# Prologue, retention and conv-norm scheduling: engine choice for weight splits, Toeplitz table set-up, activation order and a halved layernorm multiply

A Trainium2 kernel in raw Bass, reviewed for correctness before it was run.

## The reference

~~~python
import jax, jax.numpy as jnp
from jax import lax
import numpy as np
D_MODEL = 1024
BATCH = 1
SEQ = 256
DEPTH = 1
D_MIX = D_MODEL
D_CONV = D_MIX // 2
D_RET = D_MIX - D_CONV
N_RET_HEADS = 4
RET_HEAD_DIM = D_RET // N_RET_HEADS
CONV_WIDTH = 31
CHUNK = 128
D_FF = ((8 * D_MODEL // 3 + 255) // 256) * 256
D_PLE = 256
ROPE_BASE = 10000.0
EPS = 1e-6
D_IN = 2 * D_CONV + 4 * D_RET
def rmsnorm(x, w):
    xf = x.astype(jnp.float32)
    y = xf * lax.rsqrt(jnp.mean(xf * xf, axis=-1, keepdims=True) + EPS)
    return (y * w.astype(jnp.float32)).astype(x.dtype)
def layernorm(x, w, b):
    xf = x.astype(jnp.float32)
    mu = jnp.mean(xf, axis=-1, keepdims=True)
    var = jnp.mean(jnp.square(xf - mu), axis=-1, keepdims=True)
    y = (xf - mu) * lax.rsqrt(var + EPS)
    return (y * w.astype(jnp.float32) + b.astype(jnp.float32)).astype(x.dtype)
def rotary(t, pos):
    half = t.shape[-1] // 2
    freqs = ROPE_BASE ** (-jnp.arange(half, dtype=jnp.float32) / half)
    ang = pos[:, None] * freqs[None, :]
    cos = jnp.cos(ang)[None, :, None, :]
    sin = jnp.sin(ang)[None, :, None, :]
    t1, t2 = t[..., :half], t[..., half:]
    return jnp.concatenate([t1 * cos - t2 * sin, t1 * sin + t2 * cos], axis=-1)
def conformer_conv(u_a, u_b, dw_w, dw_b, ln_w, ln_b):
    u = u_a * jax.nn.sigmoid(u_b)
    y = lax.conv_general_dilated(
        u, dw_w[:, None, :].astype(u.dtype), window_strides=(1,),
        padding=[(CONV_WIDTH - 1, 0)],
        dimension_numbers=("NWC", "WIO", "NWC"),
        feature_group_count=D_CONV)
    y = y + dw_b
    y = layernorm(y, ln_w, ln_b)
    return jax.nn.silu(y)
def chunkwise_retention(q, k, v):
    b, s, h, dh = q.shape
    nc = s // CHUNK
    log_g = jnp.log(1.0 - 2.0 ** (-5.0 - jnp.arange(h, dtype=jnp.float32)))
    idx = jnp.arange(CHUNK, dtype=jnp.float32)
    rel = idx[:, None] - idx[None, :]
    decay_in = jnp.where(rel >= 0, jnp.exp(log_g[:, None, None] * jnp.maximum(rel, 0.0)), 0.0)
    q_decay = jnp.exp(log_g[:, None] * (idx + 1.0))[None, :, :, None]
    k_decay = jnp.exp(log_g[:, None] * (CHUNK - 1.0 - idx))[None, :, :, None]
    chunk_decay = jnp.exp(log_g * CHUNK)[None, :, None, None]
    def to_chunks(t):
        return t.reshape(b, nc, CHUNK, h, dh).transpose(1, 0, 3, 2, 4)
    def step(state, qkv):
        qc, kc, vc = qkv
        scores = jnp.einsum("bhid,bhjd->bhij", qc, kc) * decay_in[None]
        inner = jnp.einsum("bhij,bhjd->bhid", scores, vc)
        cross = jnp.einsum("bhid,bhde->bhie", qc, state) * q_decay
        new_state = state * chunk_decay + jnp.einsum("bhjd,bhje->bhde", kc * k_decay, vc)
        return new_state, inner + cross
    state0 = jnp.zeros((b, h, dh, dh), jnp.float32)
    _, out = lax.scan(step, state0, (to_chunks(q), to_chunks(k), to_chunks(v)))
    return out.transpose(1, 0, 3, 2, 4).reshape(b, s, h, dh)
def retention_group(hq, hk, hv, hg):
    b, s, _ = hq.shape
    shp = (b, s, N_RET_HEADS, RET_HEAD_DIM)
    pos = jnp.arange(s, dtype=jnp.float32)
    q = rotary(hq.reshape(shp).astype(jnp.float32), pos)
    k = rotary(hk.reshape(shp).astype(jnp.float32), pos) * (RET_HEAD_DIM ** -0.5)
    v = hv.reshape(shp).astype(jnp.float32)
    o = chunkwise_retention(q, k, v)
    o = o * lax.rsqrt(jnp.mean(o * o, axis=-1, keepdims=True) + EPS)
    o = o.reshape(b, s, D_RET).astype(hg.dtype)
    return jax.nn.silu(hg) * o
def first_inputs(seed: int = 0) -> dict:
    key = jax.random.key(seed)
    ks = jax.random.split(key, 20)
    f32 = jnp.float32
    def nrm(k, shape, scale):
        return jax.random.normal(k, shape, f32) * scale
    def gain(k, shape):
        return 1.0 + 0.01 * jax.random.normal(k, shape, f32)
    L = DEPTH
    return {
        "x": nrm(ks[0], (BATCH, SEQ, D_MODEL), 1.0),
        "p": nrm(ks[1], (DEPTH, BATCH, SEQ, D_PLE), 1.0),
        "mix_pre_norm": gain(ks[2], (L, D_MODEL)),
        "w_in": nrm(ks[3], (L, D_MODEL, D_IN), D_MODEL ** -0.5),
        "conv_dw_w": nrm(ks[4], (L, CONV_WIDTH, D_CONV), CONV_WIDTH ** -0.5),
        "conv_dw_b": nrm(ks[5], (L, D_CONV), 0.01),
        "conv_ln_w": gain(ks[6], (L, D_CONV)),
        "conv_ln_b": nrm(ks[7], (L, D_CONV), 0.01),
        "w_out": nrm(ks[8], (L, D_MIX, D_MODEL), D_MIX ** -0.5),
        "mix_post_norm": gain(ks[9], (L, D_MODEL)),
        "ffn_pre_norm": gain(ks[10], (L, D_MODEL)),
        "w_ffn_gate": nrm(ks[11], (L, D_MODEL, D_FF), D_MODEL ** -0.5),
        "w_ffn_up": nrm(ks[12], (L, D_MODEL, D_FF), D_MODEL ** -0.5),
        "w_ffn_down": nrm(ks[13], (L, D_FF, D_MODEL), D_FF ** -0.5),
        "ffn_post_norm": gain(ks[14], (L, D_MODEL)),
        "w_ple_gate": nrm(ks[15], (L, D_MODEL, D_MODEL), D_MODEL ** -0.5),
        "w_ple_proj": nrm(ks[16], (L, D_PLE, D_MODEL), D_PLE ** -0.5),
        "ple_post_norm": gain(ks[17], (L, D_MODEL)),
    }
def first_block(x, p, mix_pre_norm, w_in, conv_dw_w, conv_dw_b, conv_ln_w, conv_ln_b,
              w_out, mix_post_norm, ffn_pre_norm, w_ffn_gate, w_ffn_up, w_ffn_down,
              ffn_post_norm, w_ple_gate, w_ple_proj, ple_post_norm):
    for i in range(DEPTH):
        h = rmsnorm(x, mix_pre_norm[i])
        u = h @ w_in[i]
        c0, c1 = D_CONV, 2 * D_CONV
        u_a, u_b = u[..., :c0], u[..., c0:c1]
        hq = u[..., c1:c1 + D_RET]
        hk = u[..., c1 + D_RET:c1 + 2 * D_RET]
        hv = u[..., c1 + 2 * D_RET:c1 + 3 * D_RET]
        hg = u[..., c1 + 3 * D_RET:]
        y_conv = conformer_conv(u_a, u_b, conv_dw_w[i], conv_dw_b[i], conv_ln_w[i], conv_ln_b[i])
        y_ret = retention_group(hq, hk, hv, hg)
        y = jnp.concatenate([y_conv, y_ret], axis=-1) @ w_out[i]
        x = x + rmsnorm(y, mix_post_norm[i])
        h = rmsnorm(x, ffn_pre_norm[i])
        f = (jax.nn.silu(h @ w_ffn_gate[i]) * (h @ w_ffn_up[i])) @ w_ffn_down[i]
        x = x + rmsnorm(f, ffn_post_norm[i])
        e = jax.nn.sigmoid(x @ w_ple_gate[i]) * (p[i].astype(x.dtype) @ w_ple_proj[i])
        x = x + rmsnorm(e, ple_post_norm[i])
    return x
GRID_W = 64
MEM_LEN = 256
HG_HEADS = 8
HG_DIM = 128
HG_WIDTH = HG_HEADS * HG_DIM
HG_CHUNK = 64
NA_HEADS = 8
NA_DIM = 64
NA_WIDTH = NA_HEADS * NA_DIM
NA_KH = 8
NA_KW = 16
CA_HEADS = 4
CA_DIM = 128
CA_WIDTH = CA_HEADS * CA_DIM
N_BRANCH = 3
D_FF_2 = 2816
CONV_W = 3
F_FLOOR = 1e-12
MASK_NEG = -1e30
IN_SIZES = (HG_WIDTH,) * 5 + (NA_WIDTH,) * 3 + (CA_WIDTH,) + (D_MODEL,) * N_BRANCH
IN_COLS = sum(IN_SIZES)
def rmsnorm_2(x, g):
    xf = x.astype(jnp.float32)
    y = xf * lax.rsqrt(jnp.mean(xf * xf, axis=-1, keepdims=True) + EPS)
    return (y * g.astype(jnp.float32)).astype(x.dtype)
def to_heads(a, n):
    b, t, w = a.shape
    return a.reshape(b, t, n, w // n).transpose(0, 2, 1, 3)
def split_cols(a):
    return jnp.split(a, np.cumsum(IN_SIZES)[:-1].tolist(), axis=-1)
def gla_chunk_scan(q, k, v, log_f):
    b, h, t, dk = q.shape
    dv = v.shape[-1]
    n = t // HG_CHUNK
    def chunks(a):
        return jnp.moveaxis(a.reshape(b, h, n, HG_CHUNK, a.shape[-1]), 2, 0)
    tri = jnp.tril(jnp.ones((HG_CHUNK, HG_CHUNK), dtype=bool))[:, :, None]
    def step(S, inp):
        qc, kc, vc, gc = inp
        cum = jnp.cumsum(gc, axis=2)
        diff = cum[:, :, :, None, :] - cum[:, :, None, :, :]
        decay = jnp.where(tri, jnp.exp(jnp.where(tri, diff, 0.0)), 0.0)
        scores = jnp.einsum('bhtk,bhsk,bhtsk->bhts', qc, kc, decay)
        o = jnp.einsum('bhts,bhsv->bhtv', scores, vc) + jnp.einsum('bhtk,bhkv->bhtv', qc * jnp.exp(cum), S)
        last = cum[:, :, -1:, :]
        S = jnp.exp(last[:, :, 0, :, None]) * S + jnp.einsum('bhsk,bhsv->bhkv', kc * jnp.exp(last - cum), vc)
        return S, o
    S0 = jnp.zeros((b, h, dk, dv), q.dtype)
    _, o = lax.scan(step, S0, (chunks(q), chunks(k), chunks(v), chunks(log_f)))
    return jnp.moveaxis(o, 0, 2).reshape(b, h, t, dv)
def hgrn2_branch(zq, zi, zf_fwd, zf_bwd, zg, lb, gnorm, w_o):
    f32 = jnp.float32
    dt = zq.dtype
    b, t = zq.shape[:2]
    q = to_heads(jax.nn.silu(zq.astype(f32)) * HG_DIM ** -0.5, HG_HEADS)
    v = to_heads(zi.astype(f32), HG_HEADS)
    def one_direction(zf, lb_d, reverse):
        zf = zf.astype(f32)
        f = lb_d + (1.0 - lb_d) * jax.nn.sigmoid(zf)
        log_f = jnp.log(jnp.maximum(f, F_FLOOR))
        k = (1.0 - lb_d) * jax.nn.sigmoid(-zf)
        ins = (q, to_heads(k, HG_HEADS), v, to_heads(log_f, HG_HEADS))
        if reverse:
            ins = tuple(jnp.flip(a, axis=2) for a in ins)
            return jnp.flip(gla_chunk_scan(*ins), axis=2)
        return gla_chunk_scan(*ins)
    o = one_direction(zf_fwd, lb[0], False) + one_direction(zf_bwd, lb[1], True)
    o = rmsnorm_2(o.transpose(0, 2, 1, 3), gnorm)
    gate = jax.nn.silu(zg.astype(f32)).reshape(o.shape)
    o = (o * gate).reshape(b, t, HG_WIDTH).astype(dt)
    return o @ w_o
def neighbourhood_attention(zq, zk, zv, rpb, w_o):
    b, t, _ = zq.shape
    rows = t // GRID_W
    kh = min(NA_KH, rows)
    r = np.arange(rows)
    row_idx = np.clip(r - kh // 2, 0, rows - kh)[:, None] + np.arange(kh)[None, :]
    c = np.arange(GRID_W)
    col_start = np.clip(c - NA_KW // 2, 0, GRID_W - NA_KW)
    col_mask = (c[None, :] >= col_start[:, None]) & (c[None, :] < col_start[:, None] + NA_KW)
    dr = row_idx - r[:, None] + (NA_KH - 1)
    dc = np.clip(c[None, :] - c[:, None], -(NA_KW - 1), NA_KW - 1) + (NA_KW - 1)
    bias = rpb[:, dr[:, None, :, None], dc[None, :, None, :]]
    def grid(a):
        return a.reshape(b, rows, GRID_W, NA_HEADS, NA_DIM)
    q = grid(zq) * NA_DIM ** -0.5
    k = grid(zk)[:, row_idx]
    v = grid(zv)[:, row_idx]
    s = jnp.einsum('brqhd,brkwhd->bhrqkw', q, k).astype(jnp.float32) + bias.astype(jnp.float32)
    s = jnp.where(col_mask[:, None, :], s, MASK_NEG)
    p = jax.nn.softmax(s.reshape(b, NA_HEADS, rows, GRID_W, kh * GRID_W), axis=-1)
    p = p.reshape(s.shape).astype(zv.dtype)
    o = jnp.einsum('bhrqkw,brkwhd->brqhd', p, v).reshape(b, t, NA_WIDTH)
    return o @ w_o
def memory_cross_attention(zq, mem_n, w_kv, w_o):
    b, t, _ = zq.shape
    m = mem_n.shape[1]
    q = zq.reshape(b, t, CA_HEADS, CA_DIM) * CA_DIM ** -0.5
    kv = (mem_n @ w_kv).reshape(b, m, 2, CA_HEADS, CA_DIM)
    s = jnp.einsum('bthd,bmhd->bhtm', q, kv[:, :, 0]).astype(jnp.float32)
    p = jax.nn.softmax(s, axis=-1).astype(zq.dtype)
    o = jnp.einsum('bhtm,bmhd->bthd', p, kv[:, :, 1]).reshape(b, t, CA_WIDTH)
    return o @ w_o
def conv_ffn(h, w_up, conv_w, conv_b, w_down):
    t = h.shape[1]
    u = h @ w_up
    up = jnp.pad(u, ((0, 0), (CONV_W // 2, CONV_W // 2), (0, 0)))
    u = sum(up[:, j:j + t] * conv_w[j] for j in range(CONV_W)) + conv_b
    a, g = jnp.split(u, 2, axis=-1)
    return (jax.nn.gelu(a) * g) @ w_down
def second_inputs(seed: int = 0) -> dict:
    key = jax.random.key(seed)
    ks = jax.random.split(key, 19)
    def nrm(k, shape, scale):
        return jax.random.normal(k, shape, jnp.float32) * scale
    return {
        'x': nrm(ks[0], (BATCH, SEQ, D_MODEL), 1.0),
        'mem': nrm(ks[1], (BATCH, MEM_LEN, D_MODEL), 1.0),
        'norm_mix': 1.0 + nrm(ks[2], (DEPTH, D_MODEL), 0.02),
        'w_in': nrm(ks[3], (DEPTH, D_MODEL, IN_COLS), D_MODEL ** -0.5),
        'hg_lb_logits': nrm(ks[4], (DEPTH, 2, HG_WIDTH), 1.0),
        'hg_gnorm': 1.0 + nrm(ks[5], (DEPTH, HG_DIM), 0.02),
        'w_hg_o': nrm(ks[6], (DEPTH, HG_WIDTH, D_MODEL), HG_WIDTH ** -0.5),
        'na_rpb': nrm(ks[7], (DEPTH, NA_HEADS, 2 * NA_KH - 1, 2 * NA_KW - 1), 0.1),
        'w_na_o': nrm(ks[8], (DEPTH, NA_WIDTH, D_MODEL), NA_WIDTH ** -0.5),
        'mem_norm': 1.0 + nrm(ks[9], (D_MODEL,), 0.02),
        'w_mem_kv': nrm(ks[10], (DEPTH, D_MODEL, 2 * CA_WIDTH), D_MODEL ** -0.5),
        'w_ca_o': nrm(ks[11], (DEPTH, CA_WIDTH, D_MODEL), CA_WIDTH ** -0.5),
        'w_out': nrm(ks[12], (DEPTH, D_MODEL, D_MODEL), D_MODEL ** -0.5),
        'norm_ffn': 1.0 + nrm(ks[13], (DEPTH, D_MODEL), 0.02),
        'w_up': nrm(ks[14], (DEPTH, D_MODEL, 2 * D_FF_2), D_MODEL ** -0.5),
        'conv_w': nrm(ks[15], (DEPTH, CONV_W, 2 * D_FF_2), CONV_W ** -0.5),
        'conv_b': nrm(ks[16], (DEPTH, 2 * D_FF_2), 0.01),
        'w_down': nrm(ks[17], (DEPTH, D_FF_2, D_MODEL), D_FF_2 ** -0.5),
        'norm_final': 1.0 + nrm(ks[18], (D_MODEL,), 0.02),
    }
def second_block(x, mem, norm_mix, w_in, hg_lb_logits, hg_gnorm, w_hg_o, na_rpb, w_na_o, mem_norm,
              w_mem_kv, w_ca_o, w_out, norm_ffn, w_up, conv_w, conv_b, w_down, norm_final):
    p_lb = jax.nn.softmax(hg_lb_logits.astype(jnp.float32), axis=0)
    lower_bounds = jnp.clip(jnp.cumsum(p_lb, axis=0) - p_lb[0], 0.0, 1.0)
    mem_n = rmsnorm_2(mem, mem_norm)
    for l in range(DEPTH):
        h = rmsnorm_2(x, norm_mix[l])
        (hq, hi, hff, hfb, hg, nq, nk, nv, cq, g_hg, g_na, g_ca) = split_cols(h @ w_in[l])
        y_hg = hgrn2_branch(hq, hi, hff, hfb, hg, lower_bounds[l], hg_gnorm[l], w_hg_o[l])
        y_na = neighbourhood_attention(nq, nk, nv, na_rpb[l], w_na_o[l])
        y_ca = memory_cross_attention(cq, mem_n, w_mem_kv[l], w_ca_o[l])
        merged = jax.nn.sigmoid(g_hg) * y_hg + jax.nn.sigmoid(g_na) * y_na + jax.nn.sigmoid(g_ca) * y_ca
        x = x + merged @ w_out[l]
        x = x + conv_ffn(rmsnorm_2(x, norm_ffn[l]), w_up[l], conv_w[l], conv_b[l], w_down[l])
    return rmsnorm_2(x, norm_final)
def setup_inputs(seed=0):
    out = dict(first_inputs(seed))
    for name, value in second_inputs(seed + 1).items():
        if name != "x":
            out[name + "_2"] = value
    return out
def reference(
    x, p, mix_pre_norm, w_in, conv_dw_w, conv_dw_b, conv_ln_w, conv_ln_b, w_out, mix_post_norm,
    ffn_pre_norm, w_ffn_gate, w_ffn_up, w_ffn_down, ffn_post_norm, w_ple_gate, w_ple_proj,
    ple_post_norm, mem_2, norm_mix_2, w_in_2, hg_lb_logits_2, hg_gnorm_2, w_hg_o_2, na_rpb_2,
    w_na_o_2, mem_norm_2, w_mem_kv_2, w_ca_o_2, w_out_2, norm_ffn_2, w_up_2, conv_w_2, conv_b_2,
    w_down_2, norm_final_2,
):
    x = first_block(
        x, p, mix_pre_norm, w_in, conv_dw_w, conv_dw_b, conv_ln_w, conv_ln_b, w_out,
        mix_post_norm, ffn_pre_norm, w_ffn_gate, w_ffn_up, w_ffn_down, ffn_post_norm,
        w_ple_gate, w_ple_proj, ple_post_norm,
    )
    return second_block(
        x, mem_2, norm_mix_2, w_in_2, hg_lb_logits_2, hg_gnorm_2, w_hg_o_2, na_rpb_2, w_na_o_2,
        mem_norm_2, w_mem_kv_2, w_ca_o_2, w_out_2, norm_ffn_2, w_up_2, conv_w_2, conv_b_2,
        w_down_2, norm_final_2,
    )
_drawn_inputs = setup_inputs
def setup_inputs(seed=0):
    import zlib
    import numpy as np
    out = dict(_drawn_inputs(seed))
    spreads = {}
    factors = {'mix_pre_norm': 4.206,
     'conv_dw_b': 4.367,
     'conv_ln_w': 7.924,
     'conv_ln_b': 8.0,
     'mix_post_norm': 7.139,
     'ffn_pre_norm': 7.204,
     'ffn_post_norm': 8.0,
     'ple_post_norm': 27.666,
     'norm_mix_2': 8.0,
     'hg_gnorm_2': 8.0,
     'na_rpb_2': 33.574,
     'mem_norm_2': 21.428,
     'norm_ffn_2': 19.438,
     'conv_b_2': 39.753,
     'norm_final_2': 21.562}
    for name, (base, spread) in spreads.items():
        noise = np.random.default_rng([zlib.crc32(name.encode()), seed]).standard_normal(out[name].shape)
        drawn = base * np.exp(spread * noise) if base else spread * noise
        out[name] = __import__('jax').numpy.asarray(drawn.astype(out[name].dtype))
    for name, factor in factors.items():
        out[name] = (out[name] * factor).astype(out[name].dtype)
    return out
~~~

## The kernel before

This version passed the check below.

Parts that the change does not touch are left out, as marked.

~~~python
from contextlib import ExitStack
import numpy as np
import concourse.bass as bass
from concourse import mybir
P = 128
D = 1024
S = 256
KT = D // P
DC = 512
DFF = 2816
FT = DFF // P
CW = 31
EPS = 1e-6
HG = 8
NA = 8
CA = 4
RET = 4
RAW = 3
UNITS = 4
UB = 8
SBUF_WORDS = 52912
PJ = 3
ALU = mybir.AluOpType
ACT = mybir.ActivationFunctionType
F32 = mybir.dt.float32
R32 = mybir.dt.float32r
I32 = mybir.dt.int32
AX = mybir.AxisListType
STAGES = [
    ("conv", 4, 16, "dve"), ("qk", 4, 16, "act"), ("v", 2, 16, "act"), ("g", 2, 16, "act"),
    ("memk", 2, 16, "act"), ("wout", 4, 16, "act"), ("memv", 2, 16, "act"),
    ("ff", 22, 16, "dve"), ("down", 4, 2 * FT, "act"), ("ple", 4, 16, "dve"),
    ("hff", 4, 16, "act"), ("hfb", 4, 16, "act"), ("hq", 4, 16, "act"), ("hi", 4, 16, "act"),
    ("hg", 4, 16, "act"), ("nq", 2, 16, "act"), ("nk", 2, 16, "act"), ("nv", 2, 16, "act"), ("cq", 2, 16, "act"),
    ("mhg", 8, 16, "dve"), ("mca", 8, 12, "dve"), ("mna", 8, 12, "dve"),
    ("wout2", 4, 16, "dve"), ("up", 22, 16, "dve"), ("down2", 4, 2 * FT, "dve"),
]
FILLS = [(name, j, nb, who) for name, n, nb, who in STAGES for j in range(n)]
INDEX = {(name, j): n for n, (name, j, _, _) in enumerate(FILLS)}
FIRST_BLOCK = [sum(f[2] for f in FILLS[:n]) for n in range(len(FILLS) + 1)]
NBLOCKS = FIRST_BLOCK[-1]
NSLOTS = NBLOCKS // 16
NUNITS = NBLOCKS // UB
TOKEN_STAGES = ("v", "memv", "hi", "nv")
_ENDS = sorted({FIRST_BLOCK[n + 1] for n in range(len(FILLS))} | {UB * (u + 1) for u in range(NUNITS)})
STEP = {end: n + 1 for n, end in enumerate(_ENDS)}
def fill_step(n):
    return STEP[FIRST_BLOCK[n + 1]]
def unit_step(u):
    return STEP[UB * (u + 1)]
_BUSY = [(INDEX[("hq", 0)], INDEX[("cq", 1)])]
_POOL_ONLY = [(INDEX[("conv", 0)], INDEX[("wout", 0)]), (INDEX[("mhg", 0)], INDEX[("mhg", 1)]),
              (INDEX[("mca", 0)], INDEX[("mna", 7)])]
def _within(u, ranges):
    return any(FIRST_BLOCK[a] <= UB * u < FIRST_BLOCK[b + 1] for a, b in ranges)
def _lo_engine(u):
    if _within(u, _POOL_ONLY):
        return "pool"
    busy = _within(u, _BUSY)
    return "dve" if u % 4 == 0 or (u % 4 == 2 and not busy) else "pool"
LO_ENGINE = [_lo_engine(u) for u in range(NUNITS)]
STATS = [("mix_pre", 2), ("mem", 2), ("ln_mean", 0), ("ln_var", 1),
         ("mix_post", 4), ("ffn_pre", 4), ("ffn_post", 4), ("ple_post", 4), ("mix2", 4),
         ("ffn2", 4), ("final", 4)]
STAT = {name: n for n, (name, _) in enumerate(STATS)}
ROOTS = [name for name, _ in STATS if name != "ln_mean"]
SQ_BEFORE = {name: sum(c for _, c in STATS[:n]) for n, (name, _) in enumerate(STATS)}
VEC_SIZES = [("mix_pre", 8), ("dw_w", 4 * CW), ("dw_b", 4), ("ln_w", 4), ("ln_b", 4), ("mix_post", 8),
             ("ffn_pre", 8), ("ffn_post", 8), ("ple_post", 8), ("norm_mix2", 8), ("lb", 16), ("gnorm", 1),
             ("mem_norm", 8), ("norm_ffn2", 8), ("conv_w", 3 * 44), ("conv_b", 44), ("norm_final", 8)]
VEC = {}
for _n, _c in VEC_SIZES:
    VEC[_n] = sum(c for n, c in VEC_SIZES[:len(VEC)])
NVEC = sum(c for _, c in VEC_SIZES)
CONST = {"m1024": 0, "m512": P, "m128": 2 * P, "ident": 3 * P, "mask": 4 * P}
LEVELS = [1, 2, 4, 8, 16, 32, 64]
NCONST = 4 * P + len(LEVELS) * P
def lo_count(u, who):
    return sum(1 for e in LO_ENGINE[:u + 1] if e == who)
def ahead_target(n):
    return min(NUNITS, FIRST_BLOCK[n] // UB + UNITS)
def split_target(n):
# ... lines 83 to 87 left out
def program(nc, xt, memt, pt, wstream, wproj, vecs, consts, rope_tab, decay_tab, rpb, out, toep):
    ctx = ExitStack()
    with ctx:
        def sb(name, shape):
            return ctx.enter_context(nc.sbuf_tensor(name, [P] + shape, F32))
        def sem(name):
            return ctx.enter_context(nc.semaphore(name))
# ... lines 95 to 112 left out
        con = place("con", [NCONST])
        rstd = place("rstd", [2 * S])
        rstd_h = place("rstd_h", [S])
        std = place("std", [2 * S])
# ... lines 117 to 127 left out
        conv_in = at(0, "conv_in", 4, CW - 1 + S)
        conv_y = at(5, "conv_y", 4, S)
        q_raw = at(9, "q_raw", RET, S)
        k_raw = at(13, "k_raw", RET, S)
# ... lines 132 to 174 left out
        pj = [ctx.enter_context(nc.psum_tensor(f"pj{i}", [P, 2, S], F32)) for i in range(PJ)]
        sc = [ctx.enter_context(nc.psum_tensor(f"sc{i}", [P, 512], F32)) for i in range(4)]
        st = ctx.enter_context(nc.psum_tensor("st", [P, 512], F32))
# ... lines 178 to 184 left out
        hi_ready = sem("hi_ready")
        lo_ready = {"dve": sem("lo_ready_dve"), "pool": sem("lo_ready_pool")}
        pe_step = sem("pe_step")
        load_ple = sem("load_ple")
# ... lines 189 to 221 left out
        pad_ready = sem("pad_ready")
        conv_ready = sem("conv_ready")
        rope_ready = sem("rope_ready")
        sc_done = sem("sc_done")
# ... lines 226 to 241 left out
        hg_out = sem("hg_out")
        toep_zero = sem("toep_zero")
        toep_row = sem("toep_row")
        toep_load = sem("toep_load")
        toep_sel = sem("toep_sel")
# ... lines 247 to 267 left out
        def mat(name, i=0):
            c = CONST[name] + i * P
            return con[:, c:c + P]
        def fi(name, j=0):
            return INDEX[(name, j)]
        def bank(name, j):
            return pj[fi(name, j) % PJ]
        def gate_slot(name, j):
            return (freed_count(fi(name, j), "dve") - 1) % 2
        def wait_gate_slot(eng, name, j):
            d = freed_count(fi(name, j), "dve") - 1
            if d >= 2:
                eng.wait_ge(freed["dve"], d - 1)
        def wait_read(eng, name, j):
            n = fi(name, j)
            eng.wait_ge(freed[FILLS[n][3]], freed_count(n, FILLS[n][3]))
        H_PAIRS = {"mix_pre": 0, "ffn_pre": 4, "mix2": 8, "ffn2": 12}
        X_PAIRS = {"mix_post": 0, "ffn_post": 4, "ple_post": 8}
        SC_RET, SC_RO = 0, RET
        SC_LEVEL = 2 * RET
        SC_CROSS = SC_LEVEL + 4 * (1 + len(LEVELS))
        SC_HGO = SC_CROSS + 4
# ... lines 290 to 292 left out
        SIDE_FILLS = [(name, j) for name, j, _, _ in FILLS if name in ("hi", "hg", "nq", "nk", "nv", "cq")]
        LEVEL_AFTER = {1: 0, 3: 1, 5: 2, 7: 3, 9: 4, 11: 5, 12: 6}
        DIAGONAL_AFTER, CROSS_AFTER = 1, 13
        HEADS = [("ca", i) for i in range(CA)] + [("na", i) for i in range(NA)]
        NHEADS = len(HEADS)
        MERGE_FILLS = [(name, j) for name, j, _, _ in FILLS if name in ("mhg", "mna", "mca")]
# ... lines 299 to 308 left out
        def _(sp):
# ... lines 310 to 314 left out
            for n in range(NSLOTS):
                if n >= RAW:
                    for who in ("dve", "pool"):
                        c = lo_count(2 * (n - RAW) + 1, who)
                        if c:
                            sp.wait_ge(lo_ready[who], c)
                if n == FIRST_BLOCK[fi("mhg", 1)] // 16:
                    sp.wait_ge(toep_row, 16)
                    sp.wait_ge(level_ready, 1 + len(LEVELS))
                    for half in range(2):
                        for hd in range(NA):
                            off = (hd * 15 + 5 - half) * P
                            src = bass.AP(tensor=toep.tensor, offset=toep.offset + off, ap=[[1, 64], [P, 6], [1, 64]])
                            sp.dma_start(toep_t[64 * half:64 * half + 64, hd].rearrange("p (d c) -> p d c", c=64),
                                         src).then_inc(toep_load, 16)
                sp.dma_start(raw[:, n % RAW], wstream[n]).then_inc(slot_ready[n % RAW], 16)
                if n == 1:
                    sp.dma_start(mem_x[:], memt).then_inc(load_mem, 16)
                if n == 6:
                    sp.dma_start(rope[:], rope_tab).then_inc(load_side, 16)
                    sp.dma_start(decay[:], decay_tab).then_inc(load_side, 16)
                    sp.dma_start(con[:, 4 * P:], consts[:, 4 * P:]).then_inc(load_side, 16)
                if n == fi("ff", 4):
                    sp.wait_ge(pe_step, fill_step(fi("ff", 0)))
                    sp.dma_start(p_in[:], pt).then_inc(load_ple, 16)
                    sp.dma_start(w_ple[:], wproj).then_inc(load_ple, 16)
            for p in range(4):
                sp.wait_ge(out_ready, p + 1)
                sp.dma_start(out[:, 2 * p:2 * p + 2], y[:, 2 * p:2 * p + 2]).then_inc(stored, 16)
            sp.wait_ge(stored, 64)
        @block.gpsimd
        def _(pool):
            chain = [0]
            def link(ins):
                chain[0] += 1
                ins.then_inc(pool_chain, 1)
                return chain[0]
            nc.gpsimd.memset(conv_in[:, :, 0:CW - 1], 0.0).then_inc(pad_ready, 1)
            nc.gpsimd.memset(prod_tmp[:, 0, 0:P], 0.0).then_inc(zero_ready, 1)
            pool.wait_ge(zero_ready, 1)
            pool.dma_start(toep, prod_tmp[0:NA * 15, 0, 0:P]).then_inc(toep_zero, 16)
            pool.wait_ge(toep_zero, 16)
            pool.dma_start(toep[:, 48:79], rpb).then_inc(toep_row, 16)
            pool.wait_ge(toep_row, 16)
            fed = [0]
            def feed(target):
                for u in range(fed[0], target):
                    if LO_ENGINE[u] == "pool":
                        pool.wait_ge(hi_ready, u + 1)
                        nc.gpsimd.tensor_tensor(w_lo[:, u % UNITS], unit_of_raw(u), as_f32(w_hi[:, u % UNITS]),
                                                ALU.subtract).then_inc(lo_ready["pool"], 1)
                fed[0] = max(fed[0], target)
            feed(ahead_target(fi("wout", 0)))
            wait_read(pool, "g", 1)
            for g in range(2):
                pool.wait_ge(o_copied, 2 * g + 2)
                o = o_ret[:, 2 * g:2 * g + 2]
                nc.gpsimd.tensor_tensor(o, o, g_ret[:, 2 * g:2 * g + 2], ALU.mult).then_inc(ret_gated, 1)
            feed(ahead_target(fi("ple", 0)))
            for i in range(4):
                pool.wait_ge(xs_hi, i + 1)
                nc.gpsimd.tensor_tensor(x_split[:, 1, 2 * i:2 * i + 2], x[:, 2 * i:2 * i + 2],
                                        as_f32(x_split[:, 0, 2 * i:2 * i + 2]), ALU.subtract).then_inc(xs_ready, 1)
            feed(ahead_target(fi("mhg", 1)))
            pool.wait_ge(toep_load, 16 * 2 * NA)
            for half in range(2):
                feed(ahead_target(fi("mhg", 1 + 2 * half)))
                pool.wait_ge(lo_ready["pool"], lo_count(fed[0] - 1, "pool"))
                v = toep_t[64 * half:64 * half + 64].rearrange("p a (d c) -> p (a d) c", c=64)
                lo, hi = v[:, :, 16:64], v[:, :, 0:48]
                a = link(nc.gpsimd.affine_select(out=lo, in_=lo, compare_op=ALU.is_ge, fill=-1e30, base=55,
                                                 pattern=[[0, NA * 6], [-1, 48]], channel_multiplier=-1))
                pool.wait_ge(pool_chain, a)
                nc.gpsimd.affine_select(out=hi, in_=hi, compare_op=ALU.is_ge, fill=-1e30, base=-56,
                                        pattern=[[0, NA * 6], [1, 48]], channel_multiplier=1
                                        ).then_inc(toep_sel, 1)
                pool.wait_ge(toep_sel, half + 1)
            feed(NUNITS)
        @block.scalar
        def _(act):
            A = nc.scalar.activation
            chain = [0]
            fed = [0]
            def feed(target):
                for u in range(fed[0], target):
                    if u % 2 == 0:
# ... lines 401 to 405 left out
            def squares_of_x(stage):
                for i in range(4):
# ... lines 408 to 411 left out
                    A(sq[:, 2 * i:2 * i + 2], x[:, 2 * i:2 * i + 2], ACT.Square).then_inc(sq_ready, 1)
            def hi_of_h(name):
                for p in range(4):
                    act.wait_ge(h_full, H_PAIRS[name] + p + 1)
                    nc.scalar.copy(h[:, 0, 2 * p:2 * p + 2], sq[:, 2 * p:2 * p + 2]).then_inc(h_hi, 1)
            def root(name, n=S):
                act.wait_ge(stat_done, STAT[name] + 1)
                if STAT[name]:
                    act.wait_ge(stat_read, STAT[name])
                A(std[:, 0:n], st[:, 0:n], ACT.Sqrt, bias=eps[:, 0:1]).then_inc(root_done, 1)
            def prime(func):
                prime.count += 1
                A(spare[:, prime.count:prime.count + 1], spare[:, 0:1], func)
            prime.count = 0
            def level_keys(i):
                b = LEVELS[i]
# ... lines 428 to 431 left out
            def wait_fill(name, j, behind=True):
                n = fi(name, j)
                feed(split_target(n))
                side = n - fi("hi", 0)
                if side in LEVEL_AFTER:
                    level_keys(LEVEL_AFTER[side])
                act.wait_ge(pe_step, fill_step(n))
                if behind:
                    feed(behind_target(n))
            def post_norm_fill(name, j):
                wait_fill(name, j, behind=j < 3)
                A(sq[:, 2 * j:2 * j + 2], bank(name, j)[:], ACT.Square).then_inc(sq_ready, 1)
                nc.scalar.copy(y[:, 2 * j:2 * j + 2], bank(name, j)[:]).then_inc(freed["act"], 1)
                feed(behind_target(fi(name, j)))
            def copy_fill(name, j, dst, func=None, view=None):
                wait_fill(name, j)
                src = bank(name, j)[:]
                if func is None:
                    nc.scalar.copy(dst, src).then_inc(freed["act"], 1)
                else:
                    A(dst, src, func).then_inc(freed["act"], 1)
            act.wait_ge(eps_ready, 2)
            prime(ACT.Sqrt)
            for i in range(2):
                act.wait_ge(load_x[i], 16)
                A(sq[:, 4 * i:4 * i + 4], x[:, 4 * i:4 * i + 4], ACT.Square).then_inc(sq_ready, 1)
            root("mix_pre")
            feed(2)
            act.wait_ge(lb_exp, 1)
            A(lb[:, 1], lb[:, 0], ACT.Exp).then_inc(lb_exp, 1)
            hi_of_h("mix_pre")
            feed(ahead_target(0))
            act.wait_ge(load_mem, 16)
            act.wait_ge(h_ready, H_PAIRS["mix_pre"] + 4)
            for i in range(2):
                A(sq[:, 4 * i:4 * i + 4], mem_x[:, 4 * i:4 * i + 4], ACT.Square).then_inc(sq_ready, 1)
            for j in range(4):
                wait_fill("conv", j)
                wait_gate_slot(act, "conv", j)
                A(gate_tmp[:, gate_slot("conv", j), 0], bank("conv", j)[:, 1], ACT.Sigmoid).then_inc(gate_done, 1)
            root("mem")
            for p in range(4):
                if p == 2:
                    feed(split_target(fi("qk", 0)))
                act.wait_ge(mem_full, p + 1)
                nc.scalar.copy(mem_n[:, 0, 2 * p:2 * p + 2], mem_x[:, 2 * p:2 * p + 2]).then_inc(mem_hi, 1)
            for j in range(2):
                copy_fill("qk", j, q_raw[:, 2 * j:2 * j + 2])
            for j in range(2):
                copy_fill("qk", 2 + j, k_raw[:, 2 * j:2 * j + 2])
            for j in range(2):
                copy_fill("v", j, v_ret[:, :, 256 * j:256 * j + 256])
            for j in range(2):
                copy_fill("g", j, g_ret[:, 2 * j:2 * j + 2], ACT.Silu)
            for j in range(2):
                copy_fill("memk", j, mem_k[:, 2 * j:2 * j + 2])
            prime(ACT.Sqrt)
            for hd in range(RET):
                act.wait_ge(sc_done, SC_RO + hd + 1)
                A(sq[:, 4 + hd], sc[hd][:, 0:S], ACT.Square).then_inc(ret_squares, 1)
                nc.scalar.copy(o_ret[:, hd], sc[hd][:, 0:S]).then_inc(o_copied, 1)
            act.wait_ge(ret_stat, 1)
            A(ret_roots[:], sc[0][:, 0:S], ACT.Sqrt, bias=eps[:, 0:1]).then_inc(ret_root, 1)
            act.wait_ge(conv_ready, 2)
            A(sq[:, 0:4], conv_y[:], ACT.Square).then_inc(sq_ready, 1)
            root("ln_var")
            prime(ACT.Silu)
            act.wait_ge(conv_ready, 3)
            for j in range(4):
                A(conv_y[:, j], conv_y[:, j], ACT.Silu, bias=col("ln_b", j), scale=col("ln_w", j)).then_inc(mix_full, 1)
                if j % 2:
                    act.wait_ge(mix_full, j + 1)
                    nc.scalar.copy(mix[:, 0, j - 1:j + 1], conv_y[:, j - 1:j + 1]).then_inc(mix_hi, 1)
            for g in range(2):
                act.wait_ge(ret_full, g + 1)
                nc.scalar.copy(mix[:, 0, 4 + 2 * g:6 + 2 * g], o_ret[:, 2 * g:2 * g + 2]).then_inc(mix_hi, 1)
            prime(ACT.Sqrt)
            for j in range(4):
                post_norm_fill("wout", j)
            root("mix_post")
            squares_of_x("mix_post")
            copy_fill("memv", 0, mem_v[:, :, 0:256])
            root("ffn_pre")
            hi_of_h("ffn_pre")
            copy_fill("memv", 1, mem_v[:, :, 256:512])
            for j in range(23):
                if j < 22:
                    wait_fill("ff", j)
                    wait_gate_slot(act, "ff", j)
                    A(gate_tmp[:, gate_slot("ff", j), 0], bank("ff", j)[:, 0], ACT.Silu).then_inc(gate_done, 1)
                if j:
                    wait_read(act, "ff", j - 1)
                    nc.scalar.copy(ff[:, 0, j - 1], prod_tmp[:, (j - 1) % 2]).then_inc(f_hi, 1)
            prime(ACT.Sqrt)
            for j in range(4):
                post_norm_fill("down", j)
# ... lines 528 to 533 left out
            for j in range(4):
# ... lines 535 to 537 left out
                if j == 3:
                    prime(ACT.Sqrt)
                wait_read(act, "ple", j)
                A(sq[:, 2 * j:2 * j + 2], y[:, 2 * j:2 * j + 2], ACT.Square).then_inc(sq_ready, 1)
                feed(behind_target(fi("ple", j)))
            root("ple_post")
            squares_of_x("ple_post")
            root("mix2")
            hi_of_h("mix2")
            for stage, f, k in (("hff", f_f, k_f), ("hfb", f_b, k_b)):
                for j in range(4):
# ... lines 549 to 558 left out
            def cross():
                prime(ACT.Sqrt)
                for g in range(4):
                    act.wait_ge(sc_done, SC_CROSS + 4 + g + 1)
                    nc.scalar.copy(st_hg[:, 2 * g:2 * g + 2, P:3 * P],
                                   sc[g][:].rearrange("p (a b) -> p a b", a=2)).then_inc(st_cross, 1)
            def hg_outputs():
                for g in range(5):
# ... lines 567 to 571 left out
                    if g:
                        act.wait_ge(hg_stat, g)
                        A(hg_sq[:, 2 * g - 2:2 * g], sc[g - 1][:].rearrange("p (a b) -> p a b", a=2), ACT.Sqrt,
                          bias=eps[:, 0:1]).then_inc(hg_root, 1)
            def hg_hi_part(g):
# ... lines 577 to 634 left out
            merge_split(7)
            prime(ACT.Sqrt)
            for j in range(4):
                wait_fill("wout2", j, behind=j < 3)
            squares_of_x("wout2")
            feed(behind_target(fi("wout2", 3)))
            root("ffn2")
            hi_of_h("ffn2")
            for j in range(24):
                if j < 22:
# ... lines 645 to 655 left out
                if j >= 2:
                    act.wait_ge(up_full, j - 1)
                    nc.scalar.copy(ff[:, 0, j - 2], prod_tmp[:, j % 2]).then_inc(f_hi, 1)
            prime(ACT.Sqrt)
            for j in range(4):
                wait_fill("down2", j)
# ... lines 662 to 664 left out
        def _(dve):
            V = nc.vector
# ... lines 667 to 671 left out
            def after(n):
                dve.wait_ge(dve_chain, n)
            def over(v, n):
                return v.unsqueeze(1).to_broadcast([P, n, S])
            def root(name, dst, n=S):
# ... lines 677 to 679 left out
            fed = [0]
            def feed(target):
                for u in range(fed[0], target):
                    if LO_ENGINE[u] == "dve":
# ... lines 684 to 687 left out
            def feed_fill(name, j):
                feed(split_target(fi(name, j)))
            def feed_behind(name, j):
                feed(behind_target(fi(name, j)))
            def lo_part(split, full, a, b):
                return V.tensor_tensor(split[:, 1, a:b], full, as_f32(split[:, 0, a:b]), ALU.subtract)
# ... lines 694 to 706 left out
            def post_norm(name, gain):
                root(name, rstd[:, 0:S])
                for i in range(4):
                    for t in (2 * i, 2 * i + 1):
                        n = link(V.scalar_tensor_tensor(out=y[:, t], in0=y[:, t], scalar=col(gain, t),
                                                        in1=rstd[:, 0:S], op0=ALU.mult, op1=ALU.mult))
                    after(n)
                    V.tensor_tensor(x[:, 2 * i:2 * i + 2], x[:, 2 * i:2 * i + 2], y[:, 2 * i:2 * i + 2],
# ... lines 715 to 725 left out
            V.tensor_tensor(lb[:, 0], logits, logits, ALU.subtract).then_inc(lb_exp, 1)
            norm_to_h("mix_pre", "mix_pre")
            dve.wait_ge(lb_exp, 2)
            after(link(V.reciprocal(lb[:, 2], lb[:, 1])))
# ... lines 730 to 734 left out
            def taps(tiles, until):
                for w in range(min(tap_of[j] for j in tiles), until):
                    for j in tiles:
# ... lines 738 to 742 left out
                        if w == 0:
                            seen[j] = link(V.tensor_scalar(conv_y[:, j], src, tap, col("dw_b", j), ALU.mult, ALU.add))
                            continue
                        after(seen[j])
                        ins = V.scalar_tensor_tensor(out=conv_y[:, j], in0=src, scalar=tap, in1=conv_y[:, j],
                                                     op0=ALU.mult, op1=ALU.add)
                        if min(tap_of) == CW:
                            ins.then_inc(conv_ready, 1)
                        else:
                            seen[j] = link(ins)
            dve.wait_ge(pad_ready, 1)
            for j in range(4):
                gates[0] += 1
                feed_behind("conv", j)
                wait_gate(gates[0])
                V.tensor_tensor(conv_in[:, j, CW - 1:], bank("conv", j)[:, 0], gate_tmp[:, gate_slot("conv", j), 0],
                                ALU.mult).then_inc(freed["dve"], 1)
                if j < 3:
                    dve.wait_ge(freed["dve"], j + 1)
                    taps(*(((0,), 8), ((0, 1), 10), ((0, 1), 16))[j])
            root("mem", rstd[:, 0:S])
            for p in range(5):
                if p < 4:
                    for t in (2 * p, 2 * p + 1):
                        ins = V.scalar_tensor_tensor(out=mem_x[:, t], in0=mem_x[:, t], scalar=col("mem_norm", t),
                                                     in1=rstd[:, 0:S], op0=ALU.mult, op1=ALU.mult)
                    ins.then_inc(mem_full, 1)
                if p:
# ... lines 771 to 773 left out
            dve.wait_ge(freed["dve"], 4)
            taps((2, 3), 16)
            taps((0, 1, 2, 3), 20)
            dve.wait_ge(load_side, 48)
            for i, t in enumerate((q_raw, k_raw)):
                wait_read(dve, "qk", 2 * i + 1)
                if i:
                    dve.wait_ge(rope_ready, 1)
                V.tensor_tensor(rope_a[:], t[:], over(rope[:, 0], 4), ALU.mult)
                for a, b in ((0, 64), (64, 0)):
                    sin = rope[b:b + 64, 1].unsqueeze(1).to_broadcast([64, 4, S])
                    n = link(V.tensor_tensor(rope_b[a:a + 64], t[b:b + 64], sin, ALU.mult))
                after(n)
                V.tensor_tensor(t[:], rope_a[:], rope_b[:], ALU.add).then_inc(rope_ready, 1)
            taps((0, 1, 2, 3), 26)
            for hd in range(RET):
                dve.wait_ge(sc_done, SC_RET + hd + 1)
                V.tensor_tensor(s_ret[:, hd], sc[hd][:, 0:384], decay[:, hd], ALU.mult).then_inc(s_ready, 1)
            taps((0, 1, 2, 3), CW)
            dve.wait_ge(stat_done, STAT["ln_mean"] + 1)
            V.tensor_copy(rstd[:, S:2 * S], st[:, 0:S]).then_inc(stat_read, 1)
            dve.wait_ge(stat_read, STAT["ln_mean"] + 1)
            V.tensor_tensor(conv_y[:], conv_y[:], over(rstd[:, S:2 * S], 4), ALU.subtract).then_inc(conv_ready, 1)
            dve.wait_ge(ret_root, 1)
            V.reciprocal(ret_inv[:], ret_roots[:]).then_inc(ret_inv_ready, 1)
            root("ln_var", rstd[:, 0:S])
            V.tensor_tensor(conv_y[:], conv_y[:], over(rstd[:, 0:S], 4), ALU.mult).then_inc(conv_ready, 1)
            feed_behind("memk", 1)
            def mix_lo(p):
                dve.wait_ge(mix_hi, p + 1)
                full = conv_y[:, 2 * p:2 * p + 2] if p < 2 else o_ret[:, 2 * p - 4:2 * p - 2]
                lo_part(mix, full, 2 * p, 2 * p + 2).then_inc(mix_ready, 1)
            for g in range(2):
                dve.wait_ge(ret_gated, g + 1)
                dve.wait_ge(ret_spread, g + 1)
                o = o_ret[:, 2 * g:2 * g + 2]
                V.tensor_tensor(o, o, sc[1 + g][:].rearrange("p (a b) -> p a b", a=2), ALU.mult
                                ).then_inc(ret_full, 1)
            for p in range(4):
                mix_lo(p)
            dve.wait_ge(conv_ready, 3)
            for j in range(4):
                feed_fill("wout", j)
                feed_behind("wout", j)
            wait_read(dve, "wout", 3)
            post_norm("mix_post", "mix_post")
            feed_behind("memv", 0)
            norm_to_h("ffn_pre", "ffn_pre")
            feed_behind("memv", 1)
            def ff_lo(j):
                ff_lo.count += 1
                dve.wait_ge(f_hi, ff_lo.count)
                V.tensor_tensor(ff[:, 1, j], prod_tmp[:, j % 2], as_f32(ff[:, 0, j]), ALU.subtract).then_inc(ff_ready, 1)
            ff_lo.count = 0
            for j in range(23):
                if j < 22:
                    gates[0] += 1
                    feed_behind("ff", j)
                    wait_gate(gates[0])
                    if j >= 2:
                        dve.wait_ge(ff_ready, j - 1)
                    V.tensor_tensor(prod_tmp[:, j % 2], bank("ff", j)[:, 1], gate_tmp[:, gate_slot("ff", j), 0],
                                    ALU.mult).then_inc(freed["dve"], 1)
                if j:
                    ff_lo(j - 1)
            for j in range(4):
                feed_fill("down", j)
# ... lines 841 to 980 left out
            for i, (name, j) in enumerate(MERGE_FILLS):
# ... lines 982 to 985 left out
                gv = gate_tmp[:, gate_slot(name, j), 0]
                if name == "mhg":
                    V.scalar_tensor_tensor(out=merged[:, j], in0=gv, scalar=1.0, in1=yv, op0=ALU.add,
                                           op1=ALU.mult).then_inc(freed["dve"], 1)
# ... lines 990 to 1008 left out
            for j in range(4):
                feed_fill("wout2", j)
                dve.wait_ge(pe_step, fill_step(fi("wout2", j)))
                if j < 3:
                    feed_behind("wout2", j)
# ... lines 1014 to 1045 left out
            for j in range(4):
                feed_fill("down2", j)
                dve.wait_ge(pe_step, fill_step(fi("down2", j)))
                feed_behind("down2", j)
                V.tensor_tensor(x[:, 2 * j:2 * j + 2], x[:, 2 * j:2 * j + 2], bank("down2", j)[:], ALU.add
                                ).then_inc(freed["dve"], 1)
            root("final", rstd[:, 0:S])
            for t in range(KT):
                ins = V.scalar_tensor_tensor(out=y[:, t], in0=x[:, t], scalar=col("norm_final", t), in1=rstd[:, 0:S],
                                             op0=ALU.mult, op1=ALU.mult)
                if t % 2:
                    ins.then_inc(out_ready, 1)
        @block.tensor
        def _(pe):
            mm = nc.tensor.matmul
            at_block = [0]
            PASSES = ((0, 0), (0, 1), (1, 0))
# ... lines 1063 to 1074 left out
            def open_fill(name, j):
                n = fi(name, j)
                if n >= PJ:
                    who = FILLS[n - PJ][3]
# ... lines 1079 to 1116 left out
            def stat_chunk(name, c, chunks, matrix="m1024"):
# ... lines 1118 to 1123 left out
                if c == chunks - 1:
                    last.then_inc(stat_done, 1)
            def warm(n):
                for _ in range(4 * n):
                    mm(sc[0][:, 0:P], mat("m1024"), mat("m1024"), start=True, stop=True)
            pe.wait_ge(load_mean, 16)
            warm(2)
            norm_stat("mix_pre", 2)
            warm(4)
            pe.wait_ge(load_params, 32)
            for j in range(4):
                pair("conv", j, h, ready=h_pairs("mix_pre"))
                if j == 0:
                    norm_stat("mem", 2)
            for j in range(4):
                pair("qk", j, h)
            for j in range(2):
                token_pair("v", j, h)
            for j in range(2):
                pair("g", j, h)
            pe.wait_ge(mem_ready, 4)
            pair("memk", 0, mem_n)
            pe.wait_ge(rope_ready, 2)
            for hd in range(RET):
                mm(sc[hd][:, 0:S], k_raw[:, hd, 0:P], q_raw[:, hd, :], start=True, stop=True)
                mm(sc[hd][:, S:S + P], k_raw[:, hd, P:S], q_raw[:, hd, P:S], start=True, stop=True
                   ).then_inc(sc_done, 1)
            pair("memk", 1, mem_n)
            for hd in range(RET):
                pe.wait_ge(s_ready, hd + 1)
                mm(sc[hd][:, 0:S], v_ret[:, 0, hd * P:hd * P + P], s_ret[:, hd, 0:S], start=True, stop=False)
                mm(sc[hd][:, P:S], v_ret[:, 1, hd * P:hd * P + P], s_ret[:, hd, S:S + P], start=False, stop=True
                   ).then_inc(sc_done, 1)
            pe.wait_ge(ret_squares, RET)
            pe.wait_ge(o_copied, RET)
            for hd in range(RET):
                last = mm(sc[0][32 * hd:32 * hd + 32, 0:S], mat("m128")[:, 0:32], sq[:, 4 + hd], start=True, stop=True)
            last.then_inc(ret_stat, 1)
            pe.wait_ge(conv_ready, 1)
            wait_stat("ln_mean")
            for t in range(4):
                last = mm(st[:, 0:S], mat("m512"), conv_y[:, t], start=t == 0, stop=t == 3)
            last.then_inc(stat_done, 1)
            pe.wait_ge(ret_root, 1)
            warm(3)
            pe.wait_ge(conv_ready, 2)
            wait_stat("ln_var")
            pe.wait_ge(sq_ready, SQ_BEFORE["ln_var"] + 1)
            for t in range(4):
                last = mm(st[:, 0:S], mat("m512"), sq[:, t], start=t == 0, stop=t == 3)
            last.then_inc(stat_done, 1)
            pe.wait_ge(ret_inv_ready, 1)
            for hd in range(RET):
                last = mm(sc[1 + hd // 2][:, (hd % 2) * S:(hd % 2) * S + S],
                          mat("ident")[:, 32 * hd:32 * hd + 1].to_broadcast([P, P]), ret_inv[:], start=True, stop=True)
                if hd % 2:
                    last.then_inc(ret_spread, 1)
            warm(5)
            for j in range(4):
                pair("wout", j, mix, ready=lambda kt: pe.wait_ge(mix_ready, kt // 2 + 1))
                if j:
                    stat_chunk("mix_post", j - 1, 4)
            stat_chunk("mix_post", 3, 4)
            token_pair("memv", 0, mem_n)
            norm_stat("ffn_pre", 4)
            token_pair("memv", 1, mem_n)
            for j in range(22):
                pair("ff", j, h, ready=h_pairs("ffn_pre"))
            for j in range(4):
                pair("down", j, ff, FT, ready=lambda kt: pe.wait_ge(ff_ready, kt + 1))
                if j:
# ... lines 1195 to 1207 left out
            stat_chunk("ple_post", 3, 4)
            warm(5)
            norm_stat("mix2", 4)
            warm(4)
            for stage in ("hff", "hfb", "hq"):
                for j in range(4):
# ... lines 1214 to 1332 left out
            for i, (name, j) in enumerate(MERGE_FILLS):
                b = open_fill(name, j)
                tile_out(b[:, 0], h)
                if name == "mhg":
                    tile_out(b[:, 1], o_hg_s, ready=lambda kt: pe.wait_ge(hg_split, kt // 2 + 1))
                elif name == "mca":
# ... lines 1339 to 1346 left out
            norm_stat("ffn2", 4)
            warm(4)
            for j in range(22):
                pair("up", j, h, ready=h_pairs("ffn2"))
# ... lines 1351 to 1353 left out
def host_layout(inputs):
# ... lines 1355 to 1428 left out
    return {
# ... lines 1430 to 1433 left out
        "rope_tab": np.ascontiguousarray(rope, dtype=f), "decay_tab": decay.astype(f),
        "rpb": np.ascontiguousarray(g["na_rpb_2"][0].reshape(NA * 15, 31)[:, ::-1]),
    }
def kernel(**inputs):
# ... lines 1438 to 1441 left out
    args = {k: nc.dram_tensor(k, v.shape, F32, kind="ExternalInput").ap() for k, v in arrays.items()}
    out = nc.dram_tensor("out_t", (P, KT, S), F32, kind="ExternalOutput").ap()
    toep = nc.dram_tensor("toep", (NA * 15, P), F32, kind="Internal").ap()
    program(nc, out=out, toep=toep, **args)
    r = run_bass_kernel_spmd(nc, [arrays], core_ids=[0])
    got = r.results[0]["out_t"]
    return np.ascontiguousarray(got.transpose(2, 1, 0)).reshape(1, S, D)
~~~

## The change

The change shortens the waits at the start of the kernel and around the first output projection. Pool starts splitting weights before it finishes the Toeplitz table, and takes every low-part unit through `wout` 1, so that DVE is free for the convolution and retention work. ScalarE produces the high half of `h` before the small lower-bound exponential, and loads the Sqrt table only after the retention squares and copies. The last layernorm multiply is cut in two so that SiLU can start on the first half, and PE runs fewer warm-up matmuls.

~~~diff
--- before.py
+++ after.py
@@ -48,9 +48,9 @@
     return STEP[FIRST_BLOCK[n + 1]]
 def unit_step(u):
     return STEP[UB * (u + 1)]
 _BUSY = [(INDEX[("hq", 0)], INDEX[("cq", 1)])]
-_POOL_ONLY = [(INDEX[("conv", 0)], INDEX[("wout", 0)]), (INDEX[("mhg", 0)], INDEX[("mhg", 1)]),
+_POOL_ONLY = [(INDEX[("conv", 0)], INDEX[("wout", 1)]), (INDEX[("mhg", 0)], INDEX[("mhg", 1)]),
               (INDEX[("mca", 0)], INDEX[("mna", 7)])]
 def _within(u, ranges):
     return any(FIRST_BLOCK[a] <= UB * u < FIRST_BLOCK[b + 1] for a, b in ranges)
 def _lo_engine(u):
@@ -352,19 +352,19 @@
             nc.gpsimd.memset(conv_in[:, :, 0:CW - 1], 0.0).then_inc(pad_ready, 1)
             nc.gpsimd.memset(prod_tmp[:, 0, 0:P], 0.0).then_inc(zero_ready, 1)
             pool.wait_ge(zero_ready, 1)
             pool.dma_start(toep, prod_tmp[0:NA * 15, 0, 0:P]).then_inc(toep_zero, 16)
-            pool.wait_ge(toep_zero, 16)
-            pool.dma_start(toep[:, 48:79], rpb).then_inc(toep_row, 16)
-            pool.wait_ge(toep_row, 16)
             fed = [0]
             def feed(target):
                 for u in range(fed[0], target):
                     if LO_ENGINE[u] == "pool":
                         pool.wait_ge(hi_ready, u + 1)
                         nc.gpsimd.tensor_tensor(w_lo[:, u % UNITS], unit_of_raw(u), as_f32(w_hi[:, u % UNITS]),
                                                 ALU.subtract).then_inc(lo_ready["pool"], 1)
                 fed[0] = max(fed[0], target)
+            feed(ahead_target(fi("qk", 0)))
+            pool.wait_ge(toep_zero, 16)
+            pool.dma_start(toep[:, 48:79], rpb).then_inc(toep_row, 16)
             feed(ahead_target(fi("wout", 0)))
             wait_read(pool, "g", 1)
             for g in range(2):
                 pool.wait_ge(o_copied, 2 * g + 2)
@@ -456,12 +456,12 @@
                 act.wait_ge(load_x[i], 16)
                 A(sq[:, 4 * i:4 * i + 4], x[:, 4 * i:4 * i + 4], ACT.Square).then_inc(sq_ready, 1)
             root("mix_pre")
             feed(2)
+            hi_of_h("mix_pre")
+            feed(ahead_target(0))
             act.wait_ge(lb_exp, 1)
             A(lb[:, 1], lb[:, 0], ACT.Exp).then_inc(lb_exp, 1)
-            hi_of_h("mix_pre")
-            feed(ahead_target(0))
             act.wait_ge(load_mem, 16)
             act.wait_ge(h_ready, H_PAIRS["mix_pre"] + 4)
             for i in range(2):
                 A(sq[:, 4 * i:4 * i + 4], mem_x[:, 4 * i:4 * i + 4], ACT.Square).then_inc(sq_ready, 1)
@@ -484,21 +484,21 @@
             for j in range(2):
                 copy_fill("g", j, g_ret[:, 2 * j:2 * j + 2], ACT.Silu)
             for j in range(2):
                 copy_fill("memk", j, mem_k[:, 2 * j:2 * j + 2])
-            prime(ACT.Sqrt)
             for hd in range(RET):
                 act.wait_ge(sc_done, SC_RO + hd + 1)
                 A(sq[:, 4 + hd], sc[hd][:, 0:S], ACT.Square).then_inc(ret_squares, 1)
                 nc.scalar.copy(o_ret[:, hd], sc[hd][:, 0:S]).then_inc(o_copied, 1)
+            prime(ACT.Sqrt)
             act.wait_ge(ret_stat, 1)
             A(ret_roots[:], sc[0][:, 0:S], ACT.Sqrt, bias=eps[:, 0:1]).then_inc(ret_root, 1)
             act.wait_ge(conv_ready, 2)
             A(sq[:, 0:4], conv_y[:], ACT.Square).then_inc(sq_ready, 1)
             root("ln_var")
             prime(ACT.Silu)
-            act.wait_ge(conv_ready, 3)
-            for j in range(4):
+            for j in range(4):
+                act.wait_ge(conv_ready, 3 + j // 2)
                 A(conv_y[:, j], conv_y[:, j], ACT.Silu, bias=col("ln_b", j), scale=col("ln_w", j)).then_inc(mix_full, 1)
                 if j % 2:
                     act.wait_ge(mix_full, j + 1)
                     nc.scalar.copy(mix[:, 0, j - 1:j + 1], conv_y[:, j - 1:j + 1]).then_inc(mix_hi, 1)
@@ -796,9 +796,11 @@
             V.tensor_tensor(conv_y[:], conv_y[:], over(rstd[:, S:2 * S], 4), ALU.subtract).then_inc(conv_ready, 1)
             dve.wait_ge(ret_root, 1)
             V.reciprocal(ret_inv[:], ret_roots[:]).then_inc(ret_inv_ready, 1)
             root("ln_var", rstd[:, 0:S])
-            V.tensor_tensor(conv_y[:], conv_y[:], over(rstd[:, 0:S], 4), ALU.mult).then_inc(conv_ready, 1)
+            for i in range(2):
+                v = conv_y[:, 2 * i:2 * i + 2]
+                V.tensor_tensor(v, v, over(rstd[:, 0:S], 2), ALU.mult).then_inc(conv_ready, 1)
             feed_behind("memk", 1)
             def mix_lo(p):
                 dve.wait_ge(mix_hi, p + 1)
                 full = conv_y[:, 2 * p:2 * p + 2] if p < 2 else o_ret[:, 2 * p - 4:2 * p - 2]
@@ -810,9 +812,9 @@
                 V.tensor_tensor(o, o, sc[1 + g][:].rearrange("p (a b) -> p a b", a=2), ALU.mult
                                 ).then_inc(ret_full, 1)
             for p in range(4):
                 mix_lo(p)
-            dve.wait_ge(conv_ready, 3)
+            dve.wait_ge(conv_ready, 4)
             for j in range(4):
                 feed_fill("wout", j)
                 feed_behind("wout", j)
             wait_read(dve, "wout", 3)
@@ -1164,9 +1166,9 @@
             for t in range(4):
                 last = mm(st[:, 0:S], mat("m512"), conv_y[:, t], start=t == 0, stop=t == 3)
             last.then_inc(stat_done, 1)
             pe.wait_ge(ret_root, 1)
-            warm(3)
+            warm(2)
             pe.wait_ge(conv_ready, 2)
             wait_stat("ln_var")
             pe.wait_ge(sq_ready, SQ_BEFORE["ln_var"] + 1)
             for t in range(4):
~~~

## The check

The check is the build for the chip, then a run in the instruction-level simulator with its race detector on. The run must end, and the outputs must be finite and agree with the reference within bounds. The ways it can end:

A. it passes
B. a data race: two accesses to the same memory (SBUF, PSUM or DRAM) that nothing orders, a PSUM bank conflict among them
C. a semaphore race: a wait that different increments can meet, or an increment or clear that is not ordered with a wait and can change what the wait sees
D. deadlock or hang: instructions wait on each other for ever, whether the build finds the cycle, the simulator stops, or the run times out
E. NaN or inf turns up in an output or on the way
F. wrong values: finite, but they differ from the reference by more than the check allows
G. a read of memory that was never written or still holds another tile's data, or an access out of bounds
H. the build refuses the kernel: no space, an operand or instruction that the hardware rules do not allow, or a check of the builder such as low-precision accumulation
I. the chip stops the program with an error

## The review, before the run

**Low-part engine choice.** `FIRST_BLOCK` of `wout` 0 is 224, so its units are 28 and 29, and `wout` 1 is units 30 and 31. Only unit 30 changes owner, from DVE to Pool, because 31 was already Pool's.
- Pool's `feed(ahead_target(fi("wout", 0)))` runs to 28 + 4 = 32. It already waited for `hi_ready` 32 there to serve unit 31, so there is no new wait cycle.
- The high halves of 30 and 31 need slots 2 and 3 back from `memk` 1. That does not depend on `ret_gated`, which Pool raises afterwards.
- The visible counts come from `LO_ENGINE` through `lo_count`. SP's raw-slot wait skips a zero DVE count with `if c`.
- DVE loses its `hi_ready` wait for unit 30. Its next consumers wait on `ret_gated`, which Pool raises after `hi_ready` 32 and `o_copied`, so that ordering is still covered.
- Both engines do the same fp32 subtraction.

**Toeplitz table in DRAM.** The zero fill still precedes the row write through `pool.wait_ge(toep_zero, 16)`. SP's reads still follow `sp.wait_ge(toep_row, 16)`. Pool's removed `toep_row` wait guarded nothing else: its `affine_select` calls wait on `toep_load`. SP needs `toep_row` only at `mhg` 1, long after unit 11, so holding the row DMA behind 12 units cannot block.

**`prod_tmp` (least trusted place).** The zero-fill DMA reads `prod_tmp[0:NA * 15, 0, 0:P]`, and Pool now confirms it only after units 0 to 11. The visible next writer is DVE at `ff` 0. Every Pool low part from unit 12 on follows the `toep_zero` wait, and PE consumes those units before `ff`, so that write is ordered. A fault would need `prod_tmp` to share bytes with a buffer written during `conv` or early `qk`. Its placement is not shown, though its use as idle scratch suggests storage of its own.

**`lb_exp`.** DVE raises it to 1 before `norm_to_h("mix_pre", ...)` and waits for 2 only after that call. ScalarE now runs `hi_of_h`, feeds to unit 4, then waits for 1 and raises it to 2. `hi_of_h` needs only `h_full`. Units 2 and 3 reuse no weight slot and need only the early raw loads. There is no cycle, and the wait for 1 can be met only by DVE's increment.

**`conv_ready`.** The final tap raises it to 1, the mean subtraction to 2, the two multiplies to 3 and 4.
- PE waits for 1 and 2. ScalarE waits for 2, then `3 + j // 2`, giving 3, 3, 4, 4. DVE waits for 4. All increments are DVE's, in order.
- At value 3, tiles 0 and 1 are complete. SiLU rewrites them in place while DVE works on tiles 2 and 3, so the bytes are disjoint.
- The multiplies follow ScalarE's squares through `sq_ready`, PE and `root("ln_var")`.
- `rstd[:, 0:S]` is next overwritten in `post_norm("mix_post", ...)`, after `dve.wait_ge(conv_ready, 4)`, so both readers are done.
- `over(rstd[:, 0:S], 2)` matches the `[P, 2, S]` slice.

**Moved `prime(ACT.Sqrt)`.** The sequence of `prime` calls is unchanged, so each call writes the same `spare` column. Square and copy do not need the Sqrt prime.

**`warm(2)`.** It only drops four matmuls into `sc[0]`, after `ret_root` shows ScalarE has read that bank. No result or semaphore depends on them.

**Memory, shapes, numerics.** There is no new allocation, no new operand kind and no change of formula. The halved multiply gives the same values element by element.

Remaining doubt: an undisplayed wait on `conv_ready` 3, or an undisplayed alias of `prod_tmp`. The displayed consumers were all adjusted.

A 91%, B 4%, C 1%, D 2%, E 0.3%, F 0.7%, G 0.4%, H 0.5%, I 0.1%

Forecast: A

## The result

The version passed the check.

## Which parts matter

Each of these was run through the same check:

- the change without its part at lines 356 to 367 (from `pool.wait_ge(toep_zero, 16)`) of the kernel before: passed the check
- the change without its part at lines 499 to 800 (from `act.wait_ge(conv_ready, 3)`) of the kernel before: deadlocked ("DeadlockException: Deadlock detected! / simulate(): machine quiescent with 53 timeline(s) still parked — deadlock: /   core 0 I-1153: parked on SemWait { wait: SyncWait { sync_type: semaphore, id: 113, ant_name: Some("pe_step"), wait_mode: sem_ge_imm, wait_value: Some(33), wait_reg: None }, receive_overhead_ns: 8 }")
- the change without its part at lines 814 to 1168 (from `dve.wait_ge(conv_ready, 3)`) of the kernel before: passed the check

## Why

The version passed with the race detector on, so no detected race, hang or mismatch remains. Three of its parts were also left out one at a time. The owner change of unit 30, the later `lb_exp` exponential and the moved `prime(ACT.Sqrt)` were not, so they rest on the code and the overall pass.

**The halved multiply and its counts.** DVE raises `conv_ready` to 1 at the last tap, 2 at the mean subtraction, and 3 and 4 at the two multiplies. ScalarE waits `act.wait_ge(conv_ready, 3 + j // 2)`, that is 3, 3, 4, 4. Tiles 0 and 1 are therefore normalised before their SiLU, and tiles 2 and 3 before theirs. Had ScalarE kept a single wait for 3, its SiLU on tiles 2 and 3 would have had nothing ordering it against DVE's second multiply (not run).

**Leaving out the part at lines 499 to 800 deadlocks.** The old single multiply stops `conv_ready` at 3.
- In DVE's code order come the multiply, `mix_lo` for four pairs, then the still-changed `dve.wait_ge(conv_ready, 4)`, and only then `feed_fill("wout", j)`.
- DVE holds the only increments shown and has none left, so it waits for ever.
- The tool names a wait for `pe_step` 33. All fills this early have 16 blocks, so step 33 is block 264, the end of unit 32, the first unit of `wout` 2. `LO_ENGINE[32]` is `"dve"`.
- On PE, units 28 to 31 come first, with low parts from Pool. Unit 32 then needs a low part that DVE would split after its blocked wait.
- The waiter on step 33 is thus downstream of DVE. The body of `behind_target` and the line holding that wait are left out, so this last link is inferred.

**Leaving out the part at lines 814 to 1168 passes.** DVE's wait goes back to 3 and `warm` to 3. The wait for 4 is redundant: `mix_lo(1)` waits for `mix_hi` 2. ScalarE raises that in its `j == 3` trip, after waiting for `conv_ready` 4. Both readers of `rstd[:, 0:S]` are done before `post_norm("mix_post", "mix_post")` rewrites it, whichever value DVE waits for.

**The Toeplitz table.** The row write follows `pool.wait_ge(toep_zero, 16)`, and SP's reads follow `sp.wait_ge(toep_row, 16)`. The old order in the part at lines 356 to 367 passes too. Dropping the `toep_zero` wait would leave two DMA writes to `toep` unordered (not run).

**`prod_tmp`.** Pool confirms the zero-fill DMA before unit 12's low part. PE consumes the low parts from 12 on before `ff` 0, where DVE first writes the buffer in the lines shown.

**`lb_exp`.** DVE raises it to 1, runs `norm_to_h("mix_pre", "mix_pre")`, and only then waits for 2. ScalarE may therefore run `hi_of_h` first. Had DVE's wait for 2 stood before `norm_to_h`, ScalarE would have waited for `h_full` and DVE for `lb_exp` (not run).

**Unit 30.** Pool already fed to 28 + 4 = 32 at that point and waited for `hi_ready` 32 for unit 31, so unit 30's wait for `hi_ready` 31 asks for nothing more. The counts follow from `LO_ENGINE`.

## On a chip

The pass says nothing about whether the new schedule is faster on the chip: the Trainium skill's TensorE page says the PE clock depends on recent activity, which `warm(2)` alters, and its ScalarE page says a table-set switch costs about 2.7 µs, which the moved `prime(ACT.Sqrt)` tries to place better. Nothing shown is a hardware run.

## The review in hindsight

The forecast was right. It was decided by counting `conv_ready` to 4 and matching it with "ScalarE waits for 2, then `3 + j // 2`, giving 3, 3, 4, 4", together with the check that each SiLU touches only tiles already multiplied.

One argument was right but named a wait that is not needed: "`rstd[:, 0:S]` is next overwritten in `post_norm("mix_post", ...)`, after `dve.wait_ge(conv_ready, 4)`, so both readers are done." The wait for 4 does order the reuse, but the run with it back at 3 passed too. `mix_lo(1)` waits for `mix_hi` 2, which already lies behind ScalarE's wait for `conv_ready` 4. Following `mix_hi` back one engine would have shown it.

The review put least trust in `prod_tmp` and the delayed confirmation of the zero-fill DMA. The check passed with the confirmation both early and late, and the chain the review gave through unit 12 and later is sound.

## What to carry to other kernels

When one instruction that raises a semaphore is cut into two, recount every wait on that semaphore together with the cut: here, the raised wait without the extra increment deadlocked. The wait that a deadlock message names may sit engines away from the one that can never be met, so look for a wait above the last increment. Before calling a wait necessary to order a reuse, check whether an earlier wait already implies it.
